# A change to a kernel

A Trainium2 kernel in raw Bass for eight cores. Each change is traced through the code before it is run; then its result is given, and at the end why.

## The inputs

From the reference program:

~~~python
D_MODEL = 1024
BATCH = 1
SEQ = 1024
DEPTH = 1
MIX_WIDTH = D_MODEL
ATTN_WIDTH = MIX_WIDTH // 2
POOL_WIDTH = MIX_WIDTH - ATTN_WIDTH
N_DIFF_HEADS = 4
DIFF_HEAD_DIM = ATTN_WIDTH // N_DIFF_HEADS // 2
DIFF_V_DIM = 2 * DIFF_HEAD_DIM
POOL_WINDOWS = (2, 4, 8, 16)
N_POOL_GROUPS = len(POOL_WINDOWS)
POOL_GROUP_DIM = POOL_WIDTH // N_POOL_GROUPS
IN_WIDTH = 3 * ATTN_WIDTH + POOL_WIDTH
FF_MULTIPLE = 256
D_FF = ((8 * D_MODEL + 3 * FF_MULTIPLE - 1) // (3 * FF_MULTIPLE)) * FF_MULTIPLE
Q_BLOCK = 128
NORM_EPS = 1e-5
kernel_name = "hymba_diffattn_multiscale_pool_block"
_drawn_inputs = setup_inputs
def setup_inputs(seed: int = 0) -> dict:
    key = jax.random.key(seed)
    ks = jax.random.split(key, 14)
    f32 = jnp.float32
    def nrm(k, shape, fan_in):
        return jax.random.normal(k, shape, f32) * (fan_in ** -0.5)
    def gain(k, shape):
        return 1.0 + 0.02 * jax.random.normal(k, shape, f32)
    return {
        "x": jax.random.normal(ks[0], (BATCH, SEQ, D_MODEL), f32),
        "norm1_g": gain(ks[1], (DEPTH, D_MODEL)),
        "w_in": nrm(ks[2], (DEPTH, D_MODEL, IN_WIDTH), D_MODEL),
        "lam_qk": 0.1 * jax.random.normal(ks[3], (DEPTH, 4, DIFF_HEAD_DIM), f32),
        "subln_g": gain(ks[4], (DEPTH, DIFF_V_DIM)),
        "pool_w": nrm(ks[5], (DEPTH, N_POOL_GROUPS, POOL_GROUP_DIM, POOL_GROUP_DIM), POOL_GROUP_DIM),
        "pool_scale": gain(ks[6], (DEPTH, POOL_WIDTH)),
        "w_out": nrm(ks[7], (DEPTH, MIX_WIDTH, D_MODEL), MIX_WIDTH),
        "norm2_g": gain(ks[8], (DEPTH, D_MODEL)),
        "w_gate": nrm(ks[9], (DEPTH, D_MODEL, D_FF), D_MODEL),
        "w_up": nrm(ks[10], (DEPTH, D_MODEL, D_FF), D_MODEL),
        "w_down": nrm(ks[11], (DEPTH, D_FF, D_MODEL), D_FF),
        "final_g": gain(ks[12], (D_MODEL,)),
    }
def setup_inputs(seed=0):
    import zlib
    import numpy as np
    out = dict(_drawn_inputs(seed))
    spreads = {}
    factors = {'lam_qk': 8.0, 'subln_g': 5.884, 'pool_scale': 5.288, 'norm2_g': 5.004, 'final_g': 2.894}
    for name, (base, spread) in spreads.items():
        noise = np.random.default_rng([zlib.crc32(name.encode()), seed]).standard_normal(out[name].shape)
        drawn = base * np.exp(spread * noise) if base else spread * noise
        out[name] = __import__('jax').numpy.asarray(drawn.astype(out[name].dtype))
    for name, factor in factors.items():
        out[name] = (out[name] * factor).astype(out[name].dtype)
    return out
~~~

## The kernel

This version passes the check below. Parts that the changes do not touch are left out, as marked.

~~~python
import math
from contextlib import ExitStack
import numpy as np
import concourse.bass as bass
from concourse import mybir
F32 = mybir.dt.float32
F32R = mybir.dt.float32r
ALU = mybir.AluOpType
ACT = mybir.ActivationFunctionType
CORES = 8
P = 128
BANK = 512
KIB = 1024
SEQ = D = 1024
HD = 64
H = G = 4
FF = 2816
NT = SEQ // P
KD = D // P
HALF = SEQ // 2
ATTN = H * P
POOL_WINDOWS = (2, 4, 8, 16)
NORM_EPS = 1e-5
LAMBDA_INIT = 0.8 - 0.6 * math.exp(-0.3 * 0)
SCALE = HD ** -0.5
# ... lines 26 to 28 left out
RUNS = 4
RUN = P // RUNS
STRETCH = SEQ // RUNS
HALO = max(POOL_WINDOWS)
SEEN = HALO + RUN
OWN = RUNS * SEEN
OTILE = OWN // 2
SPLIT = 6
FC = 256
NCH = FF // FC
FB = FC // P
GU_SLOTS, DN_SLOTS, DN_HIGH = 5, 4, 3
def hybrid_block(nc, x_all, x_cols, x_own, x_res, w_q, w_k01, w_k23, w_v, w_u, w_out, w_gu, w_dn, g1_col, g2, gf, lam,
                 subln_col, pool_w, pscale_col, q_pos, k_pos, inv_count, out):
    with ExitStack() as ctx:
        def sem(name):
            return ctx.enter_context(nc.semaphore(name))
        def at(name, offset, shape, dt=F32):
            return nc.alloc_sbuf_tensor_at(name, [P, *shape], dt, offset=offset)
        RA = 2 * KIB
        RB = RA + 64 * KIB
        RC = RB + 64 * KIB
        RD = RC + 32 * KIB
        RE = RD + 28 * KIB
        RF = RE + 16 * KIB
        xT_raw = at("xT_raw", RA, [KD, SEQ])
        xT_lo = at("xT_lo", RA, [KD, SEQ], F32R)
        xT_hi = at("xT_hi", RA + 32 * KIB, [KD, SEQ], F32R)
# ... lines 57 to 59 left out
        uT = [at(f"uT{b}", RA + 56 * KIB + b * 1536, [2, OWN]) for b in range(2)]
# ... lines 61 to 65 left out
        hTo = at("hTo", RB + 56 * KIB, [KD, OWN])
# ... lines 67 to 69 left out
        wk01_high = at("wk01_high", RC + 8 * KIB, [KD, 2 * P], F32R)
        wk23_raw = [at(f"wk{h}_raw", RC + 16 * KIB + (h - 2) * 8 * KIB, [KD, P]) for h in (2, 3)]
        wk23_low = [at(f"wk{h}_low", RC + 16 * KIB + (h - 2) * 8 * KIB, [KD, P], F32R) for h in (2, 3)]
        wk23_high = [at(f"wk{h}_high", RC + 20 * KIB + (h - 2) * 8 * KIB, [KD, P], F32R) for h in (2, 3)]
        prob = at("prob", RC, [2, 2, SEQ])
        zT = at("zT", RC + 16 * KIB, [KD, H * P])
        silu_g = at("silu_g", RC + 16 * KIB, [2, FC])
        gated = at("gated", RC + 18 * KIB, [2, FC])
# ... lines 78 to 85 stand in the diff
        attT_hi = at("attT_hi", RD, [SPLIT, H, P], F32R)
# ... lines 87 to 96 stand in the diff
        h2n = at("h2n", RE, [D])
        h2T_hi = at("h2T_hi", RE + 4 * KIB, [KD, P], F32R)
        h2T_lo = at("h2T_lo", RE + 8 * KIB, [KD, P], F32R)
        y_out = at("y_out", RE + 12 * KIB, [D])
        mask = at("mask", RF, [SEQ])
# ... lines 102 to 109 stand in the diff
        ident = at("ident", RF + 14 * KIB, [P])
        small = [RF + 14 * KIB + 512]
        def tiny(name, n):
            offset, small[0] = small[0], small[0] + 32 * -(-n // 8)
            return at(name, offset, [n])
        g1c, pscale, sub_gain = tiny("g1c", KD), tiny("pscale", G), tiny("sub_gain", 2)
        qpos, mhalf = tiny("qpos", 2), tiny("mhalf", NT)
        lam_sum, lam_exp, neg_lam = tiny("lam_sum", 2), tiny("lam_exp", 2), tiny("neg_lam", 2)
        ss_o, ms_o, rs_o = tiny("ss_o", 2), tiny("ms_o", 2), tiny("rs_o", 2)
        ss_x, ms_x, rs_x = tiny("ss_x", NT), tiny("ms_x", NT), tiny("rs_x", NT)
        smax, nbias, lsum = tiny("smax", 2 * H), tiny("nbias", 2 * H), tiny("lsum", 2 * H)
        eps_l, rl2, l1_lam, cc = tiny("eps_l", H), tiny("rl2", H), tiny("l1_lam", H), tiny("cc", H)
        ss_a, ms_a, sc_a = tiny("ss_a", H), tiny("ms_a", H), tiny("sc_a", H)
        ss_2, ms_2, rs_2 = tiny("ss_2", 2), tiny("ms_2", 2), tiny("rs_2", 2)
        ss_3, ms_3, rs_3 = tiny("ss_3", 3), tiny("ms_3", 3), tiny("rs_3", 2)
        lam_at = -(-small[0] // KIB) * KIB
# ... lines 126 to 133 stand in the diff
        dn_raw = [at(f"dn_raw{i}", o, [FB, D]) for i, o in enumerate(dn_at)]
        dn_low = [at(f"dn_low{i}", o, [FB, D], F32R) for i, o in enumerate(dn_at)]
        gu_high = [at(f"gu_high{i}", o, [KD, 2 * FC], F32R) for i, o in enumerate(gu_hi_at)]
        dn_high = [at(f"dn_high{i}", o, [FB, D], F32R) for i, o in enumerate(dn_hi_at)]
# ... lines 138 to 146 stand in the diff
            return 2 * h + half + 1
        def rooted(t):
            return 1 if t < 4 else 2 if t < 6 else 3
        WO_PARTS = (slice(4, 6), slice(0, 2), slice(2, 4), slice(6, 8))
        LAST_PARTS = (slice(0, HALF), slice(HALF, HALF + 256), slice(HALF + 256, D))
        def out_cols(cols):
            return PS[:, cols.start // BANK, cols.start % BANK:(cols.stop - 1) % BANK + 1]
        def runs(ap):
            return ap.rearrange("p (r n) -> p r n", r=RUNS)
        def u_cols(g):
            return slice(HALO - POOL_WINDOWS[g], SEEN)
        xo_here = [sem(f"xo_here{i}") for i in range(2)]
# ... lines 159 to 165 stand in the diff
        wo_here = [sem(f"wo_here{i}") for i in range(4)]
        gu_here = [[sem(f"gu_here{s}_{i}") for i in range(2)] for s in range(GU_SLOTS)]
        dn_here = [sem(f"dn_here{s}") for s in range(DN_SLOTS)]
        ident_set, mhalf_set, poolc, dvec = sem("ident_set"), sem("mhalf_set"), sem("poolc"), sem("dvec")
        sq_o, sq_o_v, pow_o, xon_ready, xo_mm, hto_a, hto_v = (
# ... lines 171 to 180 stand in the diff
        t_mm, t_hi, t_lo = sem("t_mm"), sem("t_hi"), sem("t_lo")
        z_mm, z_even, z_odd, a_mm = sem("z_mm"), sem("z_even"), sem("z_odd"), sem("a_mm")
        sq_a, sq_a_v, ms_a_ready, pow_a, an_ready, at_mm, at_hi, at_lo = (
            sem("sq_a"), sem("sq_a_v"), sem("ms_a_ready"), sem("pow_a"), sem("an_ready"), sem("at_mm"), sem("at_hi"), sem("at_lo"))
        wo_hi, wo_lo, o_mm = sem("wo_hi"), sem("wo_lo"), sem("o_mm")
        x2_ready, sq_2, pow_2, h2_ready = sem("x2_ready"), sem("sq_2"), sem("pow_2"), sem("h2_ready")
        h2_mm, h2_hi, h2_lo = sem("h2_mm"), sem("h2_hi"), sem("h2_lo")
        gu_hi, gu_lo, dn_hi, dn_lo = sem("gu_hi"), sem("gu_lo"), sem("dn_hi"), sem("dn_lo")
        gu_mm, silu_done, gated_ready, ft_mm, act_hi_ready, act_lo_ready = (
            sem("gu_mm"), sem("silu_done"), sem("gated_ready"), sem("ft_mm"), sem("act_hi_ready"), sem("act_lo_ready"))
        d_mm, y_sum, y_gain, sq_3, pow_3, out_done = (
            sem("d_mm"), sem("y_sum"), sem("y_gain"), sem("sq_3"), sem("pow_3"), sem("out_done"))
        y_ready = [sem(f"y_ready{i}") for i in range(2)]
        def halves(i):
            return slice(i * HALF, (i + 1) * HALF)
        def block_cols(i):
            return slice(i * P, (i + 1) * P)
# ... lines 198 to 201 left out
        def _(sp):
            def load_xt(n):
                k, cols = xt_part(n)
                sp.dma_start(xT_raw[:, k, cols], x_cols[k, :, cols]).then_inc(xt_here[n], 16)
            def load_wk01(i):
                ks = slice(2 * i, 2 * i + 2)
                sp.dma_start(wk01_raw[:, ks, :], w_k01[:, ks, :]).then_inc(wk_here[i], 16)
            def load_wk23(h):
# ... lines 210 to 215 stand in the diff
            load_xt(1)
            load_xt(2)
# ... lines 218 to 247 stand in the diff
                    sp.wait_ge(gu_mm, c - GU_SLOTS + 1)
                for i in range(2):
                    ks = slice(4 * i, 4 * i + 4)
                    sp.dma_start(gu_raw[c % GU_SLOTS][:, ks, :], w_gu[c, :, ks, :]).then_inc(gu_here[c % GU_SLOTS][i], 16)
            def load_dn(c):
                if c >= DN_SLOTS:
                    sp.wait_ge(d_mm, c - DN_SLOTS + 1)
                sp.dma_start(dn_raw[c % DN_SLOTS][:, :, :], w_dn[c]).then_inc(dn_here[c % DN_SLOTS], 16)
            sp.wait_ge(s_read, 2 * H)
# ... lines 257 to 266 stand in the diff
            for c in range(2, NCH):
                if c + 1 < NCH:
                    load_gu(c + 1)
                load_dn(c)
                if c == 2:
                    sp.wait_ge(h2_ready, 2)
                    sp.dma_start(gf_row[:, :], gf.to_broadcast([P, D])).then_inc(gf_here, 16)
            for i in range(2):
                sp.wait_ge(y_ready[i], 1)
                sp.dma_start(out[:, halves(i)], y_out[:, halves(i)]).then_inc(out_done, 16)
            sp.wait_ge(out_done, 32)
        @block.gpsimd
        def _(gp):
# ... lines 280 to 292 left out
            rows = slice(0, OTILE)
# ... lines 294 to 311 left out
        def _(act):
# ... lines 313 to 317 left out
            def high_wk23(h):
                act.wait_ge(wk_here[2 + h], 16)
                nc.scalar.copy(wk23_high[h - 2][:, :, :], wk23_raw[h - 2][:, :, :]).then_inc(wk_hi, 1)
            def high_xt(n):
                k, cols = xt_part(n)
                act.wait_ge(xt_here[n], 16)
                nc.scalar.activation(xT_hi[:, k, cols], xT_raw[:, k, cols], ACT.Copy, scale=g1c[:, k:k + 1]).then_inc(xt_hi, 1)
            def square_x(t):
                act.wait_ge(x_here[t], 16)
                if t >= 2:
                    act.wait_ge(sq_x, t - 1)
                nc.scalar.activation(sq_junk[t % 2][:, :], xn[:, t, :], ACT.Square, accum_out=ss_x[:, t:t + 1]).then_inc(sq_x, 1)
            def high_h(t):
                act.wait_ge(pow_x, rooted(t))
# ... lines 332 to 341 stand in the diff
                    act.wait_ge(nb_ready, i + 1)
                    nc.scalar.activation(prob[:, h % 2, r, :], prob[:, h % 2, r, :], ACT.Exp, bias=nbias[:, i:i + 1],
                                         scale=SCALE, accum_out=lsum[:, i:i + 1]).then_inc(exp_done, 1)
            def high_t(h):
                if h == 0:
                    act.wait_ge(s_mm, 2)
                for b in range(2):
                    act.wait_ge(t_mm, 2 * h + b + 1)
                    blocks = bank(T_BANK + b).rearrange("p (n c) -> p n c", c=P)
                    n = min(SPLIT - 4 * b, 4)
# ... lines 352 to 363 stand in the diff
                for g in range(G):
                    nc.scalar.activation(mix_hi[:, H + g, :], bank(Y_BANK)[:, block_cols(g)], ACT.Copy,
                                         scale=pscale[:, g:g + 1]).then_inc(y_hi, 1)
            act.wait_ge(g1_here, 16)
            high_wk01(0)
            high_xt(0)
            high_xt(1)
            high_xt(2)
# ... lines 372 to 423 stand in the diff
                if i == 3:
                    act.wait_ge(y_mm, 1)
                nc.scalar.copy(wo_high[:, WO_PARTS[i], :], wo_raw[:, WO_PARTS[i], :]).then_inc(wo_hi, 1)
            def high_gu(c, i):
                ks = slice(4 * i, 4 * i + 4)
# ... lines 429 to 433 left out
                nc.scalar.copy(gu_high[c % 2][:, ks, :], gu_raw[c % GU_SLOTS][:, ks, :]).then_inc(gu_hi, 1)
# ... lines 435 to 452 left out
            for h in range(2):
                nc.scalar.activation(a_n[:, h, :], bank(A_BANK + h)[:, 0:P], ACT.Square,
                                     accum_out=ss_a[:, h:h + 1]).then_inc(sq_a, 1)
            high_gu(0, 1)
            act.wait_ge(at_mm, 1)
            nc.scalar.activation(mix_hi[:, 0:H, :], bank(AT_BANK).rearrange("p (h c) -> p h c", c=P), ACT.Copy,
                                 scale=sub_gain[:, 0:1]).then_inc(at_hi, 1)
# ... lines 460 to 464 left out
            def square_x2(i):
                act.wait_ge(x2_ready, i + 1)
                nc.scalar.activation(y_out[:, halves(i)], x2[:, halves(i)], ACT.Square, scale=D ** -0.5,
                                     accum_out=ss_2[:, i:i + 1]).then_inc(sq_2, 1)
# ... lines 469 to 496 left out
            for i, cols in enumerate(LAST_PARTS):
                act.wait_ge(y_sum, i + 1)
                nc.scalar.activation(h2n[:, cols], x2[:, cols], ACT.Square, scale=D ** -0.5,
                                     accum_out=ss_3[:, i:i + 1]).then_inc(sq_3, 1)
# ... lines 501 to 504 left out
        def _(ve):
# ... lines 506 to 515 left out
            def low_wk23(h):
                ve.wait_ge(wk_hi, 3 + h)
                nc.vector.tensor_tensor(wk23_low[h - 2][:, :, :], wk23_raw[h - 2][:, :, :],
                                        wk23_high[h - 2][:, :, :].bitcast(F32), ALU.subtract).then_inc(wk_lo, 1)
            def low_xt(n):
                k, cols = xt_part(n)
                ve.wait_ge(xt_hi, n + 1)
                nc.vector.scalar_tensor_tensor(out=xT_lo[:, k, cols], in0=xT_raw[:, k, cols], scalar=g1c[:, k:k + 1],
                                               in1=xT_hi[:, k, cols].bitcast(F32), op0=ALU.mult,
                                               op1=ALU.subtract).then_inc(xt_lo, 1)
            def low_h(t):
                ve.wait_ge(hn_hi, t + 1)
                nc.vector.scalar_tensor_tensor(out=xn_lo[:, t, :], in0=xn[:, t, :], scalar=rs_x[:, t:t + 1],
                                               in1=xn_hi[:, t, :].bitcast(F32), op0=ALU.mult,
                                               op1=ALU.subtract).then_inc(hn_lo, 1)
            def late_h(t):
# ... lines 532 to 545 stand in the diff
                first = HALO - w + 2
                ve.wait_ge(u_ready, g + 1)
                link(nc.vector.tensor_tensor(win[0][:, :, first:SEEN], u[:, :, first:SEEN], u[:, :, first - 1:SEEN - 1], ALU.add))
                a, reach = 0, 2
                while reach < w:
                    first += reach
                    link(nc.vector.tensor_tensor(win[1 - a][:, :, first:SEEN], win[a][:, :, first:SEEN],
                                                 win[a][:, :, first - reach:SEEN - reach], ALU.add))
# ... lines 554 to 556 left out
                nc.vector.tensor_tensor(runs(resid[:, g, :]), mean, u[:, :, HALO:SEEN], ALU.subtract).then_inc(res_ready, 1)
                ve.wait_ge(res_ready, g + 1)
            def mask_max(h):
                ve.wait_ge(s_mm, h + 1)
                if h >= 2:
                    ve.wait_ge(t_mm, 2 * (h - 1))
                for r in range(2):
                    i = 2 * h + r
                    nc.vector.tensor_tensor_reduce(
                        out=prob[:, h % 2, r, :],
                        in0=PS[:, S_BANK + 2 * r:S_BANK + 2 * r + 2, :].rearrange("p b n -> p (b n)"),
                        in1=mask[:, :], scale=1.0, scalar=LOWEST, op0=ALU.add, op1=ALU.max,
                        accum_out=smax[:, i:i + 1]).then_inc(s_read, 1)
                    ve.wait_ge(s_read, i + 1)
                    nc.vector.tensor_scalar(nbias[:, i:i + 1], smax[:, i:i + 1], -SCALE, None, ALU.mult).then_inc(nb_ready, 1)
            def combine(h):
                ve.wait_ge(exp_done, 2 * h + 1)
                link(nc.vector.tensor_scalar(l1_lam[:, h:h + 1], lsum[:, 2 * h:2 * h + 1], neg_lam[:, 0:1], None, ALU.mult))
                ve.wait_ge(exp_done, 2 * h + 2)
                link(nc.vector.reciprocal(rl2[:, h:h + 1], lsum[:, 2 * h + 1:2 * h + 2]))
                link(nc.vector.tensor_tensor(cc[:, h:h + 1], rl2[:, h:h + 1], l1_lam[:, h:h + 1], ALU.mult))
                for b in range(2):
                    nc.vector.scalar_tensor_tensor(out=prob[:, h % 2, 0, halves(b)], in0=prob[:, h % 2, 1, halves(b)],
                                                   scalar=cc[:, h:h + 1], in1=prob[:, h % 2, 0, halves(b)], op0=ALU.mult,
                                                   op1=ALU.add).then_inc(att_ready, 1)
            def low_t(h):
                for b in range(2):
                    n = min(SPLIT - 4 * b, 4)
                    ve.wait_ge(t_hi, 3 * h + (3 if b else 1))
                    blocks = bank(T_BANK + b).rearrange("p (n c) -> p n c", c=P)[:, 0:n, :]
                    nc.vector.tensor_tensor(attT_lo[:, 4 * b:4 * b + n, h, :], blocks,
                                            attT_hi[:, 4 * b:4 * b + n, h, :].bitcast(F32), ALU.subtract).then_inc(t_lo, 1)
            low_wk01(0)
            low_xt(0)
            low_xt(1)
            low_xt(2)
# ... lines 593 to 665 stand in the diff
            ve.wait_ge(inv_here, 16)
            pooling(0)
            pooling(1)
            def low_wo(i):
                ve.wait_ge(wo_hi, i + 1)
                nc.vector.tensor_tensor(wo_low[:, WO_PARTS[i], :], wo_raw[:, WO_PARTS[i], :],
                                        wo_high[:, WO_PARTS[i], :].bitcast(F32), ALU.subtract).then_inc(wo_lo, 1)
# ... lines 673 to 694 left out
            for h in range(2, H):
                nc.vector.tensor_tensor_reduce(out=h2n[:, block_cols(h)], in0=a_n[:, h, :], in1=a_n[:, h, :],
                                               scale=1.0, scalar=0.0, op0=ALU.mult, op1=ALU.add,
                                               accum_out=ss_a[:, h:h + 1]).then_inc(sq_a_v, 1)
# ... lines 699 to 773 left out
        def _(pe):
            def three(dst, a_hi, a_lo, b_hi, b_lo, start, stop):
                nc.tensor.matmul(dst, a_hi, b_hi, start=start, stop=False)
                nc.tensor.matmul(dst, a_hi, b_lo, start=False, stop=False)
                return nc.tensor.matmul(dst, a_lo, b_hi, start=False, stop=stop)
            def two_halves(banks, a_hi, a_lo, b_hi, b_lo, start, stop):
                for a, b, first, last in ((a_hi, b_hi, start, False), (a_hi, b_lo, False, False), (a_lo, b_hi, False, stop)):
                    mm = [nc.tensor.matmul(bank(banks + i), a, b[:, halves(i)], start=first, stop=last) for i in range(2)]
# ... lines 782 to 785 left out
            def transpose_own():
                pe.wait_ge(xon_ready, 2)
                for b in range(4):
                    for i in range(2):
                        for a in range(2):
                            c0 = i * OWN + a * OTILE
                            tr = nc.tensor.transpose(bank(XO_BANK + b)[:, c0:c0 + OTILE], xo[0:OTILE, a, block_cols(2 * b + i)],
                                                     ident[0:OTILE, 0:OTILE])
                    tr.then_inc(xo_mm, 1)
            def first_keys():
                four = [(h, half) for h in range(2) for half in range(2)]
                for half in range(2):
                    pe.wait_ge(wk_hi, 1)
                    pe.wait_ge(xt_hi, half + 1)
                    for h in range(2):
                        nc.tensor.matmul(bank(K_BANK[h, half]), wk01_high[:, 0, block_cols(h)], xT_hi[:, 0, halves(half)],
                                         start=True, stop=False)
                pe.wait_ge(wk_lo, 1)
                for h, half in four:
                    nc.tensor.matmul(bank(K_BANK[h, half]), wk01_low[:, 0, block_cols(h)], xT_hi[:, 0, halves(half)],
                                     start=False, stop=False)
                pe.wait_ge(xt_lo, 2)
                for h, half in four:
# ... lines 809 to 814 stand in the diff
                        mm = three(bank(K_BANK[h, half]), wk01_high[:, k, block_cols(h)], wk01_low[:, k, block_cols(h)],
# ... lines 816 to 863 stand in the diff
                    for i in range(4):
# ... lines 865 to 879 stand in the diff
                pe.wait_ge(pool_here, 32)
                for g in range(G):
                    mm = nc.tensor.matmul(bank(Y_BANK)[:, block_cols(g)], pw[:, g, :], resid[:, g, :], start=True, stop=True)
                mm.then_inc(y_mm, 1)
# ... lines 884 to 911 stand in the diff
            def att_h(d):
                dst = bank(d % 2).rearrange("p (h q) -> p h q", h=H)
                for kb in range(NT):
                    if d == 0:
                        if kb % 4 == 0:
                            pe.wait_ge(t_lo, 2 * (H - 1) + kb // 4 + 1)
                        if kb < SPLIT:
                            pe.wait_ge(hn_lo, kb + 1)
                        else:
                            pe.wait_ge(hn_late, kb - SPLIT + 1)
# ... lines 922 to 926 left out
                    else:
                        mm = nc.tensor.matmul(dst[:, :, q0:P], xn[:, kb, ds], attT_late[:, kb - SPLIT, :, q0:P],
                                              start=False, stop=kb == NT - 1)
                mm.then_inc(z_mm, 1)
            def values(d):
                z_copied(d)
                for h in range(H):
                    mm = nc.tensor.matmul(bank(A_BANK + h)[:, 0:P], zT[:, d, block_cols(h)], wv[:, d, block_cols(h)],
# ... lines 935 to 1053 left out
    rows = lay(x)[0]
# ... lines 1055 to 1101 left out
~~~

## The check

Each version is built for the chip and then run in the instruction-level simulator with its race detector on. The run must end, and the outputs must be finite and agree with the reference within bounds. A version can fail by a data race, a semaphore race, a deadlock, NaN or inf, wrong values, a read of memory that it has not written, or a refusal by the build. The simulator fills memory that was never written with NaN and refuses most reads of bytes that still belong to an earlier tile.

## Change 1, to the kernel above

~~~diff
--- before.py
+++ after.py
@@ -78,8 +78,8 @@
         act_hi = at("act_hi", RC + 20 * KIB, [2, FC], F32R)
         act_lo = at("act_lo", RC + 22 * KIB, [2, FC], F32R)
         a_n = at("a_n", RC + 28 * KIB, [H, P])
-        sq_junk = [at("sq_junk0", RD, [D]), at("sq_junk1", RD + 8 * KIB, [D])]
-        kpos = at("kpos", RD + 4 * KIB, [SEQ])
+        sq_junk = [at("sq_junk0", RD, [D]), at("sq_junk1", RD + 4 * KIB, [D])]
+        kpos = at("kpos", RD + 8 * KIB, [SEQ])
         xo_junk_v = at("xo_junk_v", RD + 12 * KIB, [D])
         xo = at("xo", RD + 16 * KIB, [2, D])
         xo_junk = at("xo_junk", RD + 24 * KIB, [D])
@@ -87,10 +87,8 @@
         attT_late = at("attT_late", RD + 12 * KIB, [NT - SPLIT, H, P])
         attT_lo = at("attT_lo", RD + 16 * KIB, [SPLIT, H, P], F32R)
         x2 = at("x2", RD + 24 * KIB, [D])
-        k_at = [RD, RD + 8 * KIB, RC + 16 * KIB, RC + 24 * KIB]
-        kT_f = [at(f"kT_f{h}", o, [SEQ]) for h, o in enumerate(k_at)]
-        kT_lo = [at(f"kT_lo{h}", o, [SEQ], F32R) for h, o in enumerate(k_at)]
-        kT_hi = [at(f"kT_hi{h}", o + 4 * KIB, [SEQ], F32R) for h, o in enumerate(k_at)]
+        k_at = [RD, RD + 4 * KIB, RC + 16 * KIB, RC + 20 * KIB]
+        kT = [at(f"kT{h}", o, [SEQ]) for h, o in enumerate(k_at)]
         wq = at("wq", RE, [H, KD, P])
         wu = [at(f"wu{g}", RE + g * 4 * KIB, [KD, P]) for g in range(G)]
         wv = at("wv", RE, [KD, ATTN])
@@ -102,8 +100,7 @@
         g2_row = at("g2_row", RF, [D])
         gf_row = at("gf_row", RF, [D])
         rs_row = at("rs_row", RF + 4 * KIB, [SEQ])
-        qT_hi = at("qT_hi", RF + 8 * KIB, [H, P], F32R)
-        qT_lo = at("qT_lo", RF + 10 * KIB, [H, P], F32R)
+        qT = at("qT", RF + 8 * KIB, [H, P])
         mix_hi = at("mix_hi", RF + 4 * KIB, [KD, P], F32R)
         mix_lo = at("mix_lo", RF + 8 * KIB, [KD, P], F32R)
         inv_cnt = at("inv_cnt", RF + 12 * KIB, [G, P])
@@ -126,8 +123,8 @@
         lam_in = at("lam_in", lam_at, [4, HD])
         lam_pr = at("lam_pr", lam_at + KIB, [2, HD])
         gu_at = [RC, RB, RB + 16 * KIB, RA, RA + 16 * KIB]
-        dn_at = [RD, RD + 8 * KIB, RA + 32 * KIB, RA + 40 * KIB]
-        gu_hi_at = [RB + 32 * KIB, RB + 48 * KIB]
+        dn_at = [RB + 56 * KIB, RB + 48 * KIB, RA + 32 * KIB, RA + 40 * KIB]
+        gu_hi_at = [RB + 32 * KIB, RD]
         dn_hi_at = [RD + 16 * KIB, RA + 48 * KIB, RA + 56 * KIB]
         gu_raw = [at(f"gu_raw{i}", o, [KD, 2 * FC]) for i, o in enumerate(gu_at)]
         gu_low = [at(f"gu_low{i}", o, [KD, 2 * FC], F32R) for i, o in enumerate(gu_at)]
@@ -138,9 +135,9 @@
         PS = ctx.enter_context(nc.psum_tensor("PS", [P, 8, BANK], F32))
         def bank(b):
             return PS[:, b, :]
-        K_BANK = {(0, 0): 0, (0, 1): 1, (1, 0): 2, (1, 1): 3, (2, 0): 7, (2, 1): 4, (3, 0): 7, (3, 1): 4}
-        XO_BANK, Q_BANK, RS_BANK, S_BANK, T_BANK = 4, 4, 5, 0, 5
-        U_BANK = (7, 4)
+        K_BANK = {(0, 0): 0, (0, 1): 1, (1, 0): 2, (1, 1): 3, (2, 0): 4, (2, 1): 5, (3, 0): 4, (3, 1): 5}
+        XO_BANK, Q_BANK, S_BANK, T_BANK = 4, 6, 0, 6
+        RS_BANK, U_BANK = (7, 5), (4, 5)
         Y_BANK, AT_BANK, A_BANK, H2_BANK, GU_BANK, FT_BANK = 7, 6, 2, 6, 2, 4
         WARM_BANK = 7
         def k_done(h, half):
@@ -159,7 +156,7 @@
         x_here = [sem(f"x_here{t}") for t in range(NT)]
         xt_here = [sem(f"xt_here{n}") for n in range(KD + 1)]
         g1_here, consts_here, pool_here, inv_here = sem("g1_here"), sem("consts_here"), sem("pool_here"), sem("inv_here")
-        wq_here = [sem(f"wq_here{i}") for i in range(2)]
+        wq_here = [sem(f"wq_here{h}") for h in range(H)]
         wu_here = [sem(f"wu_here{g}") for g in range(G)]
         wk_here = [sem(f"wk_here{i}") for i in range(6)]
         wv_here, x2_here, g2_here, gf_here = sem("wv_here"), sem("x2_here"), sem("g2_here"), sem("gf_here")
@@ -171,10 +168,9 @@
             sem("sq_o"), sem("sq_o_v"), sem("pow_o"), sem("xon_ready"), sem("xo_mm"), sem("hto_a"), sem("hto_v"))
         sq_x, pow_x, rs_mm, rs_row_ready = sem("sq_x"), sem("pow_x"), sem("rs_mm"), sem("rs_row_ready")
         xt_hi, xt_lo, hn_hi, hn_lo, hn_late = sem("xt_hi"), sem("xt_lo"), sem("hn_hi"), sem("hn_lo"), sem("hn_late")
-        q_mm, qt_hi, qt_lo, u_mm, u_ready = sem("q_mm"), sem("qt_hi"), sem("qt_lo"), sem("u_mm"), sem("u_ready")
+        q_mm, qt_ready, u_mm, u_ready = sem("q_mm"), sem("qt_ready"), sem("u_mm"), sem("u_ready")
         lam_ready, lam_a, mask_ready = sem("lam_ready"), sem("lam_a"), sem("mask_ready")
-        wk_hi, wk_lo, k_mm, kt_f, kt_hi, kt_lo = (
-            sem("wk_hi"), sem("wk_lo"), sem("k_mm"), sem("kt_f"), sem("kt_hi"), sem("kt_lo"))
+        wk_hi, wk_lo, k_mm, kt_ready = sem("wk_hi"), sem("wk_lo"), sem("k_mm"), sem("kt_ready")
         s_mm, s_read, nb_ready, exp_done, att_ready = (
             sem("s_mm"), sem("s_read"), sem("nb_ready"), sem("exp_done"), sem("att_ready"))
         res_ready, y_mm, y_hi, y_lo = sem("res_ready"), sem("y_mm"), sem("y_hi"), sem("y_lo")
@@ -210,6 +206,8 @@
                 sp.dma_start(wk23_raw[h - 2][:, :, :], w_k23[h - 2]).then_inc(wk_here[2 + h], 16)
             def load_x(t):
                 sp.dma_start(xn[:, t, :], x_all[t * P:(t + 1) * P, :]).then_inc(x_here[t], 16)
+            def load_wq(h):
+                sp.dma_start(wq[:, h, :, :], w_q[:, h, :, :]).then_inc(wq_here[h], 16)
             sp.dma_start(g1c[:, :], g1_col).then_inc(g1_here, 16)
             load_wk01(0)
             load_xt(0)
@@ -218,30 +216,31 @@
             for i in range(1, 4):
                 load_wk01(i)
                 load_xt(2 * i + 1)
-                if i == 3:
-                    for j in range(2):
-                        sp.dma_start(xo[0:OTILE, j, :], x_own[j * OTILE:(j + 1) * OTILE, :]).then_inc(xo_here[j], 16)
                 load_xt(2 * i + 2)
-            for i in range(2):
-                sp.dma_start(wq[:, 2 * i:2 * i + 2, :, :], w_q[:, 2 * i:2 * i + 2, :, :]).then_inc(wq_here[i], 16)
+            for j in range(2):
+                sp.dma_start(xo[0:OTILE, j, :], x_own[j * OTILE:(j + 1) * OTILE, :]).then_inc(xo_here[j], 16)
             load_wk23(2)
             for t in range(NT):
                 load_x(t)
-            load_wk23(3)
+            load_wq(0)
+            sp.dma_start(kpos[:, :], k_pos.to_broadcast([P, SEQ])).then_inc(consts_here, 16)
+            sp.dma_start(qpos[:, 0:1], q_pos).then_inc(consts_here, 16)
             sp.dma_start(lam_in[:, :, :], lam.to_broadcast([P, 4, HD])).then_inc(consts_here, 16)
             sp.dma_start(sub_gain[:, 1:2], subln_col).then_inc(consts_here, 16)
-            sp.dma_start(qpos[:, 0:1], q_pos).then_inc(consts_here, 16)
-            sp.dma_start(kpos[:, :], k_pos.to_broadcast([P, SEQ])).then_inc(consts_here, 16)
+            load_wq(1)
+            load_wk23(3)
+            load_wq(2)
+            load_wq(3)
             sp.dma_start(inv_cnt[:, :, :], inv_count.to_broadcast([P, G, P])).then_inc(inv_here, 16)
             sp.dma_start(pscale[:, :], pscale_col).then_inc(pool_here, 16)
             sp.dma_start(pw[:, :, :], pool_w).then_inc(pool_here, 16)
-            sp.wait_ge(q_mm, 1)
             for g in range(G):
+                sp.wait_ge(q_mm, g + 1)
                 sp.dma_start(wu[g][:, :, :], w_u[:, g, :, :]).then_inc(wu_here[g], 16)
             sp.wait_ge(k_mm, 2 * H)
             for i in range(4):
                 sp.dma_start(wo_raw[:, WO_PARTS[i], :], w_out[:, WO_PARTS[i], :]).then_inc(wo_here[i], 16)
-            sp.wait_ge(u_mm, 2)
+            sp.wait_ge(u_mm, G)
             sp.dma_start(wv[:, :, :], w_v).then_inc(wv_here, 16)
             def load_gu(c):
                 if c >= GU_SLOTS:
@@ -257,10 +256,11 @@
             sp.dma_start(g2_row[:, :], g2.to_broadcast([P, D])).then_inc(g2_here, 16)
             sp.wait_ge(t_mm, 2 * H)
             load_gu(0)
+            sp.wait_ge(y_mm, 1)
+            load_dn(0)
             sp.wait_ge(z_mm, KD)
             sp.dma_start(x2[:, :], x_res).then_inc(x2_here, 16)
             load_gu(1)
-            load_dn(0)
             load_gu(2)
             load_dn(1)
             sp.wait_ge(o_mm, 2)
@@ -332,10 +332,10 @@
                 nc.scalar.activation(xn_hi[:, t, :], xn[:, t, :], ACT.Copy, scale=rs_x[:, t:t + 1]).then_inc(hn_hi, 1)
             def copy_rs(i):
                 act.wait_ge(rs_mm, i + 1)
-                nc.scalar.copy(rs_row[:, halves(i)], bank(RS_BANK + i)).then_inc(rs_row_ready, 1)
-            def high_kt(h, half):
-                act.wait_ge(kt_f, k_done(h, half))
-                nc.scalar.copy(kT_hi[h][:, halves(half)], kT_f[h][:, halves(half)]).then_inc(kt_hi, 1)
+                nc.scalar.copy(rs_row[:, halves(i)], bank(RS_BANK[i])).then_inc(rs_row_ready, 1)
+            def copy_q(h):
+                act.wait_ge(q_mm, h + 1)
+                nc.scalar.copy(qT[:, h, :], bank(Q_BANK)[:, block_cols(h)]).then_inc(qt_ready, 1)
             def exps(h):
                 for r in range(2):
                     i = 2 * h + r
@@ -352,12 +352,12 @@
                     nc.scalar.copy(attT_hi[:, 4 * b:4 * b + n, h, :], blocks[:, 0:n, :]).then_inc(t_hi, 1)
                     if n < 4:
                         nc.scalar.copy(attT_late[:, :, h, :], blocks[:, n:4, :]).then_inc(t_hi, 1)
-            def copy_u(b):
-                act.wait_ge(u_mm, b + 1)
-                for i in range(2):
-                    seen = u_cols(2 * b + i)
-                    nc.scalar.copy(runs(uT[b][:, i, :])[:, :, seen],
-                                   runs(bank(U_BANK[b])[:, i * OWN:(i + 1) * OWN])[:, :, seen]).then_inc(u_ready, 1)
+            def copy_u(g):
+                act.wait_ge(u_mm, g + 1)
+                b, i = divmod(g, 2)
+                seen = u_cols(g)
+                nc.scalar.copy(runs(uT[b][:, i, :])[:, :, seen],
+                               runs(bank(U_BANK[b])[:, i * OWN:(i + 1) * OWN])[:, :, seen]).then_inc(u_ready, 1)
             def high_y():
                 act.wait_ge(y_mm, 1)
                 act.wait_ge(pool_here, 32)
@@ -372,52 +372,47 @@
             for i in range(1, 4):
                 high_wk01(i)
                 high_xt(2 * i + 1)
-                if i == 3:
-                    act.wait_ge(xo_here[0], 16)
-                    nc.scalar.activation(xo_junk[0:OTILE, :], xo[0:OTILE, 0, :], ACT.Square,
-                                         accum_out=ss_o[0:OTILE, 0:1]).then_inc(sq_o, 1)
                 high_xt(2 * i + 2)
+            act.wait_ge(xo_here[0], 16)
+            nc.scalar.activation(xo_junk[0:OTILE, :], xo[0:OTILE, 0, :], ACT.Square,
+                                 accum_out=ss_o[0:OTILE, 0:1]).then_inc(sq_o, 1)
+            high_wk23(2)
+            for t in range(4):
+                square_x(t)
             for b in range(2):
                 act.wait_ge(xo_mm, b + 1)
                 for i in range(2):
                     k = 2 * b + i
                     nc.scalar.activation(hTo[:, k, :], bank(XO_BANK + b)[:, i * OWN:(i + 1) * OWN], ACT.Copy,
                                          scale=g1c[:, k:k + 1]).then_inc(hto_a, 1)
-            high_wk23(2)
-            for t in range(6):
+            for t in range(4, NT):
                 square_x(t)
-            act.wait_ge(q_mm, 1)
-            nc.scalar.copy(qT_hi[:, :, :], bank(Q_BANK).rearrange("p (h c) -> p h c", c=P)).then_inc(qt_hi, 1)
-            square_x(6)
             high_h(0)
-            square_x(7)
-            high_h(1)
             copy_rs(0)
             copy_rs(1)
-            high_kt(0, 0)
-            high_kt(0, 1)
-            high_wk23(3)
-            high_kt(1, 0)
-            high_kt(1, 1)
+            copy_q(0)
+            high_h(1)
             act.wait_ge(lam_ready, 1)
             nc.scalar.activation(lam_exp[:, :], lam_sum[:, :], ACT.Exp).then_inc(lam_a, 1)
+            copy_q(1)
+            exps(0)
+            high_wk23(3)
             high_h(2)
-            exps(0)
-            high_kt(2, 0)
-            high_kt(2, 1)
+            exps(1)
+            copy_q(2)
+            copy_q(3)
             high_h(3)
             high_t(0)
-            exps(1)
             high_h(4)
-            high_kt(3, 0)
-            high_kt(3, 1)
             exps(2)
+            high_h(5)
             high_t(1)
-            high_h(5)
             copy_u(0)
             exps(3)
+            copy_u(1)
+            copy_u(2)
             high_t(2)
-            copy_u(1)
+            copy_u(3)
             high_t(3)
             def high_wo(i):
                 act.wait_ge(wo_here[i], 16)
@@ -532,14 +527,10 @@
                 ve.wait_ge(pow_x, rooted(t))
                 nc.vector.tensor_scalar(xn[:, t, :], xn[:, t, :], rs_x[:, t:t + 1], None, ALU.mult).then_inc(hn_late, 1)
             def scaled_kt(h, half):
-                ve.wait_ge(k_mm, k_done(h, half if h < 2 else 1))
+                ve.wait_ge(k_mm, k_done(h, 1 if h == 2 else half))
                 ve.wait_ge(rs_row_ready, half + 1)
-                nc.vector.tensor_tensor(kT_f[h][:, halves(half)], bank(K_BANK[h, half]), rs_row[:, halves(half)],
-                                        ALU.mult).then_inc(kt_f, 1)
-            def low_kt(h, half):
-                ve.wait_ge(kt_hi, k_done(h, half))
-                nc.vector.tensor_tensor(kT_lo[h][:, halves(half)], kT_f[h][:, halves(half)],
-                                        kT_hi[h][:, halves(half)].bitcast(F32), ALU.subtract).then_inc(kt_lo, 1)
+                nc.vector.tensor_tensor(kT[h][:, halves(half)], bank(K_BANK[h, half]), rs_row[:, halves(half)],
+                                        ALU.mult).then_inc(kt_ready, 1)
             def pooling(g):
                 w = POOL_WINDOWS[g]
                 u = runs(uT[g // 2][:, g % 2, :])
@@ -593,73 +584,60 @@
             for i in range(1, 4):
                 low_wk01(i)
                 low_xt(2 * i + 1)
-                if i == 3:
-                    ve.wait_ge(xo_here[1], 16)
-                    nc.vector.tensor_tensor_reduce(out=xo_junk_v[0:OTILE, :], in0=xo[0:OTILE, 1, :], in1=xo[0:OTILE, 1, :],
-                                                   scale=1.0, scalar=0.0, op0=ALU.mult, op1=ALU.add,
-                                                   accum_out=ss_o[0:OTILE, 1:2]).then_inc(sq_o_v, 1)
                 low_xt(2 * i + 2)
+            ve.wait_ge(xo_here[1], 16)
+            nc.vector.tensor_tensor_reduce(out=xo_junk_v[0:OTILE, :], in0=xo[0:OTILE, 1, :], in1=xo[0:OTILE, 1, :],
+                                           scale=1.0, scalar=0.0, op0=ALU.mult, op1=ALU.add,
+                                           accum_out=ss_o[0:OTILE, 1:2]).then_inc(sq_o_v, 1)
             ve.wait_ge(pow_o, 1)
             for i in range(2):
                 nc.vector.tensor_scalar(xo[0:OTILE, i, :], xo[0:OTILE, i, :], rs_o[0:OTILE, i:i + 1], None,
                                         ALU.mult).then_inc(xon_ready, 1)
+            low_wk23(2)
             for b in range(2, 4):
                 ve.wait_ge(xo_mm, b + 1)
                 for i in range(2):
                     k = 2 * b + i
                     nc.vector.tensor_scalar(hTo[:, k, :], bank(XO_BANK + b)[:, i * OWN:(i + 1) * OWN], g1c[:, k:k + 1], None,
                                             ALU.mult).then_inc(hto_v, 1)
-            low_wk23(2)
-            ve.wait_ge(qt_hi, 1)
-            nc.vector.tensor_tensor(qT_lo[:, :, :], bank(Q_BANK).rearrange("p (h c) -> p h c", c=P),
-                                    qT_hi[:, :, :].bitcast(F32), ALU.subtract).then_inc(qt_lo, 1)
+            for t in range(SPLIT, NT):
+                late_h(t)
+            low_h(0)
+            for h in range(2):
+                for half in range(2):
+                    scaled_kt(h, half)
             ve.wait_ge(consts_here, 16 * 4)
             nc.vector.tensor_scalar(mask[:, :], kpos[:, :], qpos[:, 0:1], MASKED, ALU.is_gt, ALU.mult).then_inc(mask_ready, 1)
-            low_h(0)
-            low_h(1)
-            for t in range(SPLIT, NT):
-                late_h(t)
-            ve.wait_ge(mask_ready, 1)
-            scaled_kt(0, 0)
-            scaled_kt(0, 1)
-            low_kt(0, 0)
-            scaled_kt(1, 0)
-            low_kt(0, 1)
-            scaled_kt(1, 1)
-            low_wk23(3)
-            low_kt(1, 0)
-            low_kt(1, 1)
-            scaled_kt(2, 0)
-            scaled_kt(2, 1)
             for r in range(2):
                 link(nc.vector.tensor_tensor(lam_pr[:, r, :], lam_in[:, 2 * r, :], lam_in[:, 2 * r + 1, :], ALU.mult))
                 link(nc.vector.reduce_sum(lam_sum[:, r:r + 1], lam_pr[:, r, :], mybir.AxisListType.X))
             nc.vector.tensor_scalar(sub_gain[:, 0:1], sub_gain[:, 1:2], 1.0 - LAMBDA_INIT, None, ALU.mult).then_inc(lam_ready, 1)
             ve.wait_ge(lam_ready, 1)
+            ve.wait_ge(mask_ready, 1)
             mask_max(0)
             ve.wait_ge(lam_a, 1)
             link(nc.vector.tensor_scalar(neg_lam[:, 1:2], lam_exp[:, 1:2], -LAMBDA_INIT, None, ALU.add))
             link(nc.vector.tensor_tensor(neg_lam[:, 0:1], neg_lam[:, 1:2], lam_exp[:, 0:1], ALU.subtract))
+            low_h(1)
+            combine(0)
+            low_wk23(3)
+            scaled_kt(2, 0)
+            scaled_kt(2, 1)
+            mask_max(1)
             low_h(2)
-            low_kt(2, 0)
-            combine(0)
-            low_kt(2, 1)
-            mask_max(1)
+            combine(1)
+            low_t(0)
             low_h(3)
-            low_t(0)
-            combine(1)
             scaled_kt(3, 0)
+            mask_max(2)
+            low_h(4)
+            combine(2)
             scaled_kt(3, 1)
-            mask_max(2)
-            low_kt(3, 0)
-            low_kt(3, 1)
-            low_h(4)
             low_t(1)
-            combine(2)
+            mask_max(3)
             low_h(5)
-            mask_max(3)
+            combine(3)
             low_t(2)
-            combine(3)
             low_t(3)
             l1 = lsum[:, :].rearrange("p (h r) -> p h r", r=2)[:, :, 0]
             nc.vector.scalar_tensor_tensor(out=eps_l[:, :], in0=l1, scalar=NORM_EPS, in1=l1, op0=ALU.mult, op1=ALU.mult)
@@ -809,6 +787,8 @@
                     nc.tensor.matmul(bank(K_BANK[h, half]), wk01_high[:, 0, block_cols(h)], xT_lo[:, 0, halves(half)],
                                      start=False, stop=False)
                 for k in range(1, KD):
+                    if k == KD - 1:
+                        transpose_own()
                     pe.wait_ge(wk_lo, k // 2 + 1)
                     pe.wait_ge(xt_lo, k + 2)
                     for h, half in four:
@@ -816,48 +796,41 @@
                                    xT_hi[:, k, halves(half)], xT_lo[:, k, halves(half)], False, k == KD - 1)
                         if k == KD - 1:
                             mm.then_inc(k_mm, 1)
-                    if k == 5:
-                        transpose_own()
-            def keys(h, half):
-                dst = bank(K_BANK[h, half])
+            def keys(h, half, first=0, last=KD):
                 pe.wait_ge(wk_lo, 3 + h)
+                for k in range(first, last):
+                    mm = three(bank(K_BANK[h, half]), wk23_high[h - 2][:, k, :], wk23_low[h - 2][:, k, :],
+                               xT_hi[:, k, halves(half)], xT_lo[:, k, halves(half)], k == 0, k == KD - 1)
+                if last == KD:
+                    mm.then_inc(k_mm, 1)
+            def queries(h):
+                pe.wait_ge(wq_here[h], 16)
                 for k in range(KD):
-                    mm = three(dst, wk23_high[h - 2][:, k, :], wk23_low[h - 2][:, k, :], xT_hi[:, k, halves(half)],
-                               xT_lo[:, k, halves(half)], k == 0, k == KD - 1)
-                mm.then_inc(k_mm, 1)
-            def queries():
-                pe.wait_ge(hto_a, 4)
-                pe.wait_ge(hto_v, 4)
-                for h in range(H):
-                    pe.wait_ge(wq_here[h // 2], 16)
-                    for k in range(KD):
-                        mm = nc.tensor.matmul(bank(Q_BANK)[:, block_cols(h)], wq[:, h, k, :], runs(hTo[:, k, :])[:, :, HALO:SEEN],
-                                              start=k == 0, stop=k == KD - 1)
+                    mm = nc.tensor.matmul(bank(Q_BANK)[:, block_cols(h)], wq[:, h, k, :], runs(hTo[:, k, :])[:, :, HALO:SEEN],
+                                          start=k == 0, stop=k == KD - 1)
                 mm.then_inc(q_mm, 1)
             def spread_roots(i):
                 pe.wait_ge(pow_x, rooted(4 * i + 3))
                 for j in range(4):
                     t = 4 * i + j
-                    tr = nc.tensor.transpose(bank(RS_BANK + i)[:, block_cols(j)], rs_x[:, t:t + 1].to_broadcast([P, P]), ident[:, :])
+                    tr = nc.tensor.transpose(bank(RS_BANK[i])[:, block_cols(j)], rs_x[:, t:t + 1].to_broadcast([P, P]), ident[:, :])
                 tr.then_inc(rs_mm, 1)
             def scores(h):
-                pe.wait_ge(kt_f, 4)
-                pe.wait_ge(qt_lo, 1)
+                pe.wait_ge(qt_ready, h + 1)
                 if h > 0:
                     pe.wait_ge(s_read, 2 * h)
                 for half in range(2):
-                    pe.wait_ge(kt_lo, 2 * h + half + 1)
-                    for a, b, first, last in ((qT_hi, kT_hi[h], True, False), (qT_hi, kT_lo[h], False, False),
-                                              (qT_lo, kT_hi[h], False, True)):
-                        for r in range(2):
-                            rows = slice(r * HD, (r + 1) * HD)
-                            mm = nc.tensor.matmul(bank(S_BANK + 2 * r + half), a[rows, h, :], b[rows, halves(half)],
-                                                  start=first, stop=last)
+                    pe.wait_ge(kt_ready, k_done(max(h, 1), 1))
+                    for r in range(2):
+                        rows = slice(r * HD, (r + 1) * HD)
+                        mm = nc.tensor.matmul(bank(S_BANK + 2 * r + half), qT[rows, h, :], kT[h][rows, halves(half)],
+                                              start=True, stop=True)
                 mm.then_inc(s_mm, 1)
             def transpose_att(h):
                 for b in range(2):
                     pe.wait_ge(att_ready, 2 * h + b + 1)
                     if h == 0:
+                        pe.wait_ge(qt_ready, H)
                         pe.wait_ge(rs_row_ready, 2)
                     else:
                         pe.wait_ge(t_lo, 2 * (h - 1) + b + 1)
@@ -865,15 +838,14 @@
                         tr = nc.tensor.transpose(bank(T_BANK + b)[:, block_cols(i)], prob[:, h % 2, 0, block_cols(4 * b + i)],
                                                  ident[:, :])
                     tr.then_inc(t_mm, 1)
-            def pool_in(b):
-                for i in range(2):
-                    g = 2 * b + i
-                    seen = u_cols(g)
-                    pe.wait_ge(wu_here[g], 16)
-                    dst = runs(bank(U_BANK[b])[:, i * OWN:(i + 1) * OWN])[:, :, seen]
-                    for k in range(KD):
-                        mm = nc.tensor.matmul(dst, wu[g][:, k, :], runs(hTo[:, k, :])[:, :, seen],
-                                              start=k == 0, stop=k == KD - 1)
+            def pool_in(g):
+                b, i = divmod(g, 2)
+                seen = u_cols(g)
+                pe.wait_ge(wu_here[g], 16)
+                dst = runs(bank(U_BANK[b])[:, i * OWN:(i + 1) * OWN])[:, :, seen]
+                for k in range(KD):
+                    mm = nc.tensor.matmul(dst, wu[g][:, k, :], runs(hTo[:, k, :])[:, :, seen],
+                                          start=k == 0, stop=k == KD - 1)
                 mm.then_inc(u_mm, 1)
             def pool_out():
                 pe.wait_ge(res_ready, G)
@@ -884,28 +856,35 @@
             pe.wait_ge(ident_set, 1)
             keep_warm(16)
             first_keys()
-            queries()
+            pe.wait_ge(hto_a, 2)
+            keys(2, 0)
             pe.wait_ge(hto_v, 4)
-            keys(2, 0)
             spread_roots(0)
+            pe.wait_ge(hto_a, 4)
             spread_roots(1)
-            pe.wait_ge(qt_lo, 1)
-            keys(2, 1)
+            queries(0)
+            pe.wait_ge(rs_row_ready, 2)
+            keys(2, 1, 0, 2)
             scores(0)
-            pe.wait_ge(kt_f, k_done(2, 0))
-            keys(3, 0)
+            queries(1)
+            keys(2, 1, 2)
             scores(1)
+            queries(2)
+            queries(3)
+            pe.wait_ge(kt_ready, k_done(2, 0))
+            keys(3, 0, 0, 2)
             transpose_att(0)
-            pe.wait_ge(kt_f, k_done(2, 1))
+            keys(3, 0, 2)
+            scores(2)
             keys(3, 1)
-            scores(2)
             transpose_att(1)
-            pe.wait_ge(kt_f, k_done(3, 0))
+            pe.wait_ge(kt_ready, k_done(3, 0))
             pool_in(0)
             scores(3)
+            pool_in(1)
+            pool_in(2)
             transpose_att(2)
-            pe.wait_ge(kt_f, k_done(3, 1))
-            pool_in(1)
+            pool_in(3)
             transpose_att(3)
             def z_copied(d):
                 pe.wait_ge(z_odd if d % 2 else z_even, d // 2 + 1)
~~~

### Trace

1. Hunks in order.
- sq_junk1 and kpos swap 4 KiB places.
- kT_f, kT_lo and kT_hi become one fp32 `kT` at RD, RD+4K, RC+16K, RC+20K. qT_hi/qT_lo become `qT` at RF+8K.
- dn slots 0 and 1 move to RB+56K and RB+48K; gu_high1 moves to RD.
- PSUM: K(2/3,·) use banks 4/5, Q uses 6, S uses 0-3, T uses 6/7, RS uses 7/5, U uses 4/5.
- Semaphores: wq_here becomes four; qt_ready and kt_ready replace the hi/lo ones.
- SP: xo later, per-head wq, wu[g] behind q_mm g+1, wv behind u_mm 4, load_dn(0) behind y_mm.
- ACT, DVE and PE orders change. `copy_q`, `queries`, `copy_u` and `pool_in` go per head or group; scores become one fp32 matmul per row half and bank; keys can be split.

2. SBUF at RD. Does kT0 meet a live sq_junk0? `scaled_kt(0, 0)` waits only rs_row_ready 1, but `late_h(6)` stands before it on DVE with pow_x 3, and copy_rs(0) follows square_x(7) on ACT. The pow_x producer is left out; ACT is FIFO in any case. attT_hi covers RD..RD+12K, so high_t(0) overwrites kT0, kT1 and kpos. It waits `s_mm, 2`, so scores 0 and 1 are done. kpos was read before mask_max(0), whose nb_ready preceded exps(0) on the same ACT queue.

3. SBUF at RC. kT2 replaces wk2_low and kT3 replaces wk2_high. `scaled_kt(2, ·)` waits k_done(2,1)=6, and k_mm becomes 6 only at the end of keys(2,1,2). scaled_kt(3,0) waits 7, later still. Both are ordered.

4. Operands: qT and kT are F32, rows 0-63 and 64-127, 512 columns. Row half r=0 writes bank `half` and r=1 writes bank 2+`half`, so the two row tiles never share a bank. Each has start and stop true. Legal.

5. Weights moved over RE: wq[h] and wu[h] share 4 KiB, and `sp.wait_ge(q_mm, g + 1)` closes that. wv waits u_mm 4, now counted once per group. dn0 at RB+56K covers hTo (6 KiB). Its last readers are pool_in, which precede pool_out's y_mm on PE. dn1 at RB+48K and gu_high1 at RD follow `z_mm, KD`; gu_high1 does so through gu_here after load_gu(1). What lies at RB+62K is left out.

6. Deadlock walk. PE: keys(2,0) needs hto_a 2, which ACT gives after squares 0-3; spread_roots(1) needs pow_x 3 and hto_a 4, after squares 4-7; queries(0), then rs_row_ready 2. scores(0) needs qt_ready 1 and kt_ready 4. copy_rs precedes copy_q(0), and DVE's four scaled_kt need only those.
Middle: keys(3,0,0,2) needs kt_ready 5, so DVE must pass combine(0), which needs exps(0), and low_wk23(3), which needs wk_hi 6 just after exps(0). transpose_att(0) needs qt_ready 4, so ACT must finish exps(1); mask_max(1) needs scores(1), already issued before it.
Late: scaled_kt(3,0) needs k_mm 7, issued before scores(2). scores(3) needs kt_ready 8, from keys(3,1), issued before it. low_t(1) needs high_t(1), whose transposes need only combine(1) and t_lo 2. No cycle.

7. Bank handovers between unlike uses. Bank 4: XO read closed by hto_a 2; K(2,0) read closed by kt_ready 5; K(3,0) read closed by kt_ready 7 before pool_in(0). Bank 5: hto_a 4, then rs_row_ready 2, then scores(2)'s kt_ready 6 before keys(3,1), then scores(3)'s kt_ready 8 before pool_in(2). Bank 7: hto_v 4 before spread_roots(0), rs_row_ready 2 before transposes. values() in banks 4/5 comes after att_h(0), whose t_lo 8 implies copy_u(3), since that precedes high_t(3) on ACT. All closed.

8. Bank 6 inside the queries. The old queries counted q_mm once, after all four heads; now each head counts and `copy_q(h)` reads `bank(Q_BANK)[:, block_cols(h)]` after q_mm h+1. Can PE write another head while ACT reads?
- h=0: scores(0) waits qt_ready 1 before queries(1). Closed.
- h=1: scores(1) waits qt_ready 2 before queries(2). Closed.
- h=2: PE runs `queries(2)` then `queries(3)` with only wq_here[3] between. copy_q(2) waits q_mm 3. Nothing makes queries(3) wait for qt_ready 3, and nothing makes copy_q(2) wait for q_mm 4.
So PE writes columns 384-511 of bank 6 while ACT may read columns 256-383 of that bank, on all partitions. The Trainium skill's PSUM page says that two engines on the same bank and quadrant collide even at disjoint columns, and that guarding must be by bank.

9. Does an indirect chain order step 8? copy_q(2) stands after exps(1), which needs mask_max(1) and thus s_mm 2, signalled by scores(1) before queries(2). That bounds it after scores(1), not after queries(3). It makes an overlap in time narrow, but no ordering edge exists.

10. U banks, same pattern. pool_in(0) writes columns 0-191 of bank 4; `copy_u(0)` waits u_mm 1; pool_in(1) writes columns 192-383 of bank 4 after scores(3), which waits qt_ready 4, s_read 6 and kt_ready 8. kt_ready 8 comes through combine(2) and exps(2), both before copy_u(0) on ACT, so they do not cover it. pool_in(3) against copy_u(2) in bank 5: transpose_att(2) between them waits att_ready 6 and t_lo 4; t_lo 4 needs high_t(1), again before copy_u(0). Unordered too, and here ACT's exps(3) lets copy_u(2) fall near pool_in(3).

11. Contrast: low_t waits `3 * h + (3 if b else 1)`, which holds DVE off bank T+1 until ACT's late copy of the same bank ends. The unchanged code thus guards by bank; the per-head and per-group splits dropped that guard.

12. Values: fp32 scores lose no precision, and groups sharing banks 6, 4 and 5 finish one after another, so first_mm clears no open sum.

13. Weighing: SBUF reuse, counts and progress close. What remains is three PE-write/ACT-read pairs in one bank with no order (queries(3)/copy_q(2) is met first). Bytes are disjoint, so a detector that looks only at bytes or at actual overlap might let it through; by bank it is a race. Forecast: a PSUM bank conflict, reported as a data race.

Verdict before the run: it fails with a data race (chance of passing: 36 in 100).

### Result

The version failed with a data race.

~~~text
PsumBankConflict: PSUM bank conflict (core 0): Activation READ(PS) and the earlier PE WRITE(PS) both use PSUM bank 6, partitions 0-31, and nothing orders them: the earlier instruction is PE instruction #224 and engine Activation is only synchronized with PE instructions through #216.
Prior Instruction I-1354 :  PE Matmult out=[dt.float32@PS_set+3456:[[4096, 128], [1, 128]]] in=[dt.float32@hTo_63_set+1360:[[1536, 128], [48, 4], [1, 32]], dt.float32@wq_95_set+3968:[[4096, 128], [1, 128]]] start_tensor_calc=False stop_tensor_calc=True tile_size=(128, 128) tile_position=(0, 0)  update:S[q_mm]++1
Current Instruction I-418 : ACT TensorCopy wait:S[q_mm]>=3 out=[dt.float32@qT_109_set+256:[[512, 128], [1, 128]]] in=[dt.float32@PS_set+3328:[[4096, 128], [1, 128]]]  update:S[qt_ready]++1
~~~

## Trying a fix

Step 8 found it: PE #224 is the last of queries(3)'s eight matmuls, and copy_q(2), waiting q_mm>=3, is ordered only through #216 on bank 6. Step 10's copy_u(0) and copy_u(2) share the slip; each reader must wait for its bank's last group.

~~~diff
--- before.py
+++ after.py
@@ -335,5 +335,5 @@
                 nc.scalar.copy(rs_row[:, halves(i)], bank(RS_BANK[i])).then_inc(rs_row_ready, 1)
             def copy_q(h):
-                act.wait_ge(q_mm, h + 1)
+                act.wait_ge(q_mm, h + 1 if h < 2 else H)
                 nc.scalar.copy(qT[:, h, :], bank(Q_BANK)[:, block_cols(h)]).then_inc(qt_ready, 1)
             def exps(h):
@@ -354,5 +354,5 @@
                         nc.scalar.copy(attT_late[:, :, h, :], blocks[:, n:4, :]).then_inc(t_hi, 1)
             def copy_u(g):
-                act.wait_ge(u_mm, g + 1)
+                act.wait_ge(u_mm, 2 * (g // 2) + 2)
                 b, i = divmod(g, 2)
                 seen = u_cols(g)
~~~

copy_q(2) now follows queries(3), copy_u(0) follows pool_in(1), and copy_u(2) follows pool_in(3), so no PE write is left beside these reads. The longer waits could deadlock, but scores(3) and transpose_att(2), which precede those matmuls, need only ACT work that stands before the copies. What remains is a second fault hidden in left-out lines, such as the moved dn and gu_high buffers. Chance of passing: 84 in 100.

The patched version passed the check.

The run confirms that the two longer waits together pass; no run tested the `copy_u` hunk alone, and the patched version was not run on a chip. The patch cures the fault, giving up the overlaps of copy_q(2), copy_u(0) and copy_u(2) with the next group's matmuls. "each reader must wait for its bank's last group" is too wide: copy_q(0) and copy_q(1) do not, and `scores` holds PE for them.

## Why change 1 failed

The rule, from the Trainium skill's PSUM page, is that two engines must not touch one bank and 32-partition quadrant at once, even at disjoint columns.

Before the change one q_mm increment covered all four heads, and one u_mm increment both groups of a bank, so ACT read after the last write.

A chip can be harmed: by that page an overlap raises `PSUM_COLLISION` and mostly gives the reader wrong data. Whether the two overlap in time on a chip was not run.

The trace in hindsight. The forecast was right. Step 8 decided it: "Nothing makes queries(3) wait for qt_ready 3" names the reported pair. Recounted, some clauses are false, though no conclusion turns on them. Step 2 says that `scaled_kt(0, 0)` waits only rs_row_ready 1, but it also waits k_mm 1. Step 6 puts hto_a 4 after squares 4-7, but ACT gives it before `square_x(4)`, and only pow_x 3 needs those squares; its "need only those" leaves out that the four `scaled_kt` calls also wait k_mm 1 to 4, which `first_keys` gives before. Step 10 places combine(2) before copy_u(0) on ACT, but `combine` runs on DVE and only exps(2) stands before copy_u(0) there. Step 9's bound through `scores(1)` holds as far as it goes; the message's sync point is later, at the end of head 2.

The result settles step 13's doubt whether a check that "looks only at bytes" might let it pass: disjoint columns were reported by bank.

Step 10's pairs in banks 4 and 5 went unreported, since the run stopped earlier. They are likely the same fault; the patched version no longer has them, because `copy_u` waits u_mm 2 for bank 4 and 4 for bank 5. Steps 2, 5 and 6 lean partly on left-out producers, such as pow_x and the call of `pool_out`.

To carry over. When one completion count for a PSUM bank is split into several, check that each reader of an early part is ordered against the matmuls that still write later columns of that bank, since disjoint columns do not keep two engines apart.
